# A change to a kernel

A Trainium2 kernel in raw Bass. Each change is traced through the code before it is run; then its result is given, and at the end why.

## The inputs

From the reference program:

~~~python
D_MODEL = 1024
BATCH = 1
SEQ = 256
DEPTH = 1
MIX_WIDTH = D_MODEL
ATT_HEADS = 8
ATT_HEAD_DIM = 64
ATT_W = ATT_HEADS * ATT_HEAD_DIM
ROPE_DIM = ATT_HEAD_DIM // 4
ROPE_THETA = 500000.0
MOBA_BLOCK = 256
MOBA_TOPK = 3
Q_BLOCK = 64
MLSTM_HEADS = 4
MLSTM_QK_DIM = 64
MLSTM_V_DIM = 128
ML_QK_W = MLSTM_HEADS * MLSTM_QK_DIM
ML_V_W = MLSTM_HEADS * MLSTM_V_DIM
MLSTM_CHUNK = 64
D_FF = 4 * D_MODEL
EPS = 1e-6
IN_SPLITS = (ATT_W, ATT_W, ATT_W, ML_QK_W, ML_QK_W, ML_V_W, ML_V_W, MLSTM_HEADS, MLSTM_HEADS)
IN_WIDTH = 3 * ATT_W + 2 * ML_QK_W + 2 * ML_V_W + 2 * MLSTM_HEADS
DEPTH_2 = 2
ATTN_HEADS = 4
HEAD_DIM = 64
ATTN_W = ATTN_HEADS * 2 * HEAD_DIM
ROT_DIM = HEAD_DIM // 4
Q_BLOCK_2 = 128
CONV_W = 512
CONV_K = 31
D_FF_2 = ((int(math.ceil(8 * D_MODEL / 3)) + 255) // 256) * 256
N_BRANCH = 2
Q_OFF = 0
K_OFF = Q_OFF + ATTN_W
V_OFF = K_OFF + ATTN_W
C_OFF = V_OFF + ATTN_W
G_OFF = C_OFF + 2 * CONV_W
N_IN = G_OFF + N_BRANCH * D_MODEL
N_MOD = 6
def setup_inputs(seed=0):
    out = dict(first_inputs(seed))
    for name, value in second_inputs(seed + 1).items():
        if name != "x":
            out[name + "_2"] = value
    return out
def setup_inputs(seed=0):
    import zlib
    import numpy as np
    out = dict(_drawn_inputs(seed))
    spreads = {}
    factors = {'b_igate': 28.357,
     'g_mlstm_out': 3.505,
     'g_mix_post': 3.405,
     'g_mlp_pre': 4.018,
     'g_mlp_post': 4.231,
     'ada_b_2': 3.423,
     'norm1_g_2': 8.0,
     'lambda_q1_2': 6.925,
     'lambda_k1_2': 5.012,
     'subln_g_2': 38.71,
     'dw_conv_b_2': 25.402,
     'conv_ln_g_2': 45.947,
     'conv_ln_b_2': 43.769,
     'norm2_g_2': 8.0,
     'final_g_2': 32.152,
     'lambda_q2_2': 2.698}
    for name, (base, spread) in spreads.items():
        noise = np.random.default_rng([zlib.crc32(name.encode()), seed]).standard_normal(out[name].shape)
        drawn = base * np.exp(spread * noise) if base else spread * noise
        out[name] = __import__('jax').numpy.asarray(drawn.astype(out[name].dtype))
    for name, factor in factors.items():
        out[name] = (out[name] * factor).astype(out[name].dtype)
    return out
~~~

## The kernel

This version passes the check below. Parts that the changes do not touch are left out, as marked.

~~~python
from contextlib import ExitStack
import numpy as np
import concourse.bass as bass
from concourse import mybir
F32 = mybir.dt.float32
F32R = mybir.dt.float32r
I32 = mybir.dt.int32
ALU = mybir.AluOpType
ACT = mybir.ActivationFunctionType
AX = mybir.AxisListType
P = 128
S = 256
# ... lines 13 to 16 left out
GT = GF // P
# ... lines 18 to 24 left out
ATTN_HEADS = 4
# ... lines 26 to 28 left out
UNITS = 8
# ... lines 30 to 35 left out
ADA_W = D
ADA_T = ADA_W // P
ADA_GROUPS = MODS // ADA_T
ADA_RING = 3
ADA_P = KD
LAMBDA_INIT = [0.8 - 0.6 * float(np.exp(-0.3 * l)) for l in range(LAYERS)]
# ... lines 42 to 52 left out
    half = QK // 8
# ... lines 54 to 79 left out
class Own:
    def __init__(self, eng, sem, steps):
        self.eng, self.sem, self.steps, self.n, self.last = eng, sem, steps, Tally(), None
# ... lines 83 to 87 left out
    def settle(self):
        self.eng.wait_ge(self.sem(self.last[0]), self.last[1])
def plan(t):
    chunks, groups = [], {}
    def group(name, w, cols, tiles, start=0):
        _, ids = groups.setdefault(name, (len(groups), []))
        for k in range(start, tiles, CK):
# ... lines 95 to 97 left out
            for lo, n in cols:
# ... lines 99 to 126 left out
    return chunks, groups
def two_blocks(nc, t, consts, out):
    chunks, groups = plan(t)
    NCH = len(chunks)
    first = {name: ids[0] for name, (_, ids) in groups.items()}
    pieces = LAYERS * ADA_GROUPS * ADA_P
    stages = [(range(groups[("out", 0)][1][1], first[(0, "in", 3)]), 5, lambda c: 1.0 if c < first[("down", 0)] else 1.15)]
# ... lines 134 to 160 left out
    for name, (_, ids) in groups.items():
# ... lines 162 to 164 left out
    with ExitStack() as ctx:
        def sb(name, shape, dt=F32, on=ctx):
            return on.enter_context(nc.sbuf_tensor(name, shape, dt))
# ... lines 168 to 170 left out
        def sem(name):
            if name not in sems:
                sems[name] = nc.alloc_semaphore(name)
            return sems[name]
# ... lines 175 to 188 left out
        rstd = sb("rstd", [P, 2, S])
# ... lines 190 to 195 left out
        cols = sb("cols", [P, 40])
        small = sb("small", [P, 24])
# ... lines 198 to 206 left out
        mo = sb("mo", [P, 4, S], on=mixA)
        wg = sb("wg", [P, KD, F0 + MH], on=mixA)
        att = ExitStack()
        att_hi = sb("att_hi", [P, 4, S], F32R, on=att)
        att_lo = sb("att_lo", [P, 4, S], F32R, on=att)
        att.close()
        hng = sb("hng", [P, KD, S], on=mixA)
        gbias = sb("gbias", [F0 + MH, 1], on=mixA)
        gate = sb("gate", [4, 8, S], on=mixA)
        acol = sb("acol", [P, TT, 4], on=mixA)
        start = ExitStack()
        rows = sb("rows", [P, P], on=start)
        adab = sb("adab", [P, P], on=start)
        cwr = sb("cwr", [P, LAYERS, GF], on=start)
        posi = sb("posi", [1, 2 * S], I32, on=start)
        posf = sb("posf", [1, 2 * S], on=start)
        start.close()
        sA = sb("sA", [P, 2, 3 * P], on=mixA)
        pA = sb("pA", [P, 2, 3 * P], on=mixA)
        ptA = sb("ptA", [P, 2, 3 * P], on=mixA)
        bcA = sb("bcA", [P, 2, 2 * S], on=mixA)
        emA = sb("emA", [P, 2, S], on=mixA)
        hmA = sb("hmA", [P, 2, S], on=mixA)
        lamr = sb("lamr", [1, LAYERS * 2, 2, QK], on=mixA)
        lamp = sb("lamp", [1, LAYERS * 2, QK], on=mixA)
        lams = sb("lams", [1, 16], on=mixA)
        mixA.close()
        mixB = ExitStack()
        qk2 = sb("qk2", [P, KD, S], on=mixB)
        v2 = sb("v2", [P, TT, GF], on=mixB)
        gates = sb("gates", [P, 16, S], on=mixB)
        cu = sb("cu", [P, GT, S + TAPS - 1], on=mixB)
        cacc = sb("cacc", [P, GT, S], on=mixB)
        csq = sb("csq", [P, GT, S], on=mixB)
        on = sb("on", [P, GT, S], on=mixB)
# ... lines 242 to 248 stand in the diff
        last.close()
        u_hi = sb("u_hi", [P, 32, S], F32R)
        u_lo = sb("u_lo", [P, 32, S], F32R)
        outf = ada_raw[:, 0:2].rearrange("p a (t s) -> p (a t) s", s=S)
        ident = cst[:, C_ID:C_ID + P]
        rot = cst[:, C_ROT:C_ROT + P]
        ones = cst[:, C_ONE:C_ONE + P]
        def pcols(name):
            at, _, tiles = pack[name]
            return parT[:, at:at + tiles]
        def banks(name):
            g = groups[name][0]
            return mm[:, 2 * (g % 2):2 * (g % 2) + 2, :]
        def tile_of(src, f):
            return src[:, f // 2, (f % 2) * S:(f % 2) * S + S]
        def freed(name):
            g = groups[name][0]
            return f"group_free{g % 2}", g // 2 + 1
        fill_at = {0: 0, MH: 1}
        ahead_of_norm = [("out", 1), ("down", 1)] + [(l, stage, 1) for l in range(LAYERS) for stage in ("out", "down")]
        todoA = [(("in", 2), 1)] + [(("in", g), j) for g in (3, 4, 5) for j in range(2)]
        def todoB(l):
            return [((l, "in", g), j) for g in (5, 6, 7, 8) for j in range(2)]
        def out_chunks(l):
            return sorted(groups[(l, "out", 0)][1] + groups[(l, "out", 1)][1])
        filled, heads_at = Tally(), []
        block = ctx.enter_context(nc.Block())
        @block.sync
        def _(sp):
            sp.dma_start(cst[:, 0:C_ADD], consts[:, 0:C_ADD]).then_inc(sem("squares_loaded"), 16)
            for half in range(2):
                f = slice(half * D // 2, (half + 1) * D // 2)
                for tt in range(TT):
                    sp.dma_start(xin[:, tt, f], t["x"][0, tt * P:tt * P + P, f]).then_inc(sem(f"x_loaded{half}"), 16)
            sp.dma_start(posi[0:1, 0:S], t["positions"]).then_inc(sem("pos_loaded"), 16)
            sp.dma_start(posi[0:1, S:2 * S], t["positions_2"]).then_inc(sem("pos_loaded"), 16)
            j = 0
            for c, (nk, parts) in enumerate(chunks):
                while j < pieces and ada_pos[j] + 3 == c:
# ... lines 288 to 290 left out
                    src = t["ada_w_2"][i // ADA_GROUPS, k * P:(k + 1) * P, i % ADA_GROUPS * ADA_W:(i % ADA_GROUPS + 1) * ADA_W]
                    sp.dma_start(ada_raw[:, j % ADA_RING, :], src).then_inc(sem(f"ada_loaded{j % ADA_RING}"), 16)
# ... lines 293 to 300 left out
                for at, w, src in parts:
                    sp.dma_start(raw[:, c % RING, 0:nk, at:at + w], src).then_inc(sem(f"raw_loaded{c % RING}"), 16)
            for i in range(4):
                kh, tt = i // TT, i % TT
                sp.wait_ge(sem(f"out_ready{kh}"), tt + 1)
                f = slice(kh * GF, kh * GF + GF)
# ... lines 307 to 309 left out
        def _(pe):
# ... lines 311 to 317 left out
            def full(ins, i):
                ins.then_inc(sem(f"bank{i}_full"), 1)
                filled(i)
            def wait(name, by=1):
                pe.wait_ge(sem(name), n(name, by))
# ... lines 323 to 327 left out
            def tile_products(b0, slot, kk, k, tiles, acts, ends, which=range(3)):
                pairs = products(slot, acts)
                for f in tiles:
                    o = mm[:, b0 + f // 2, (f % 2) * S:(f % 2) * S + S]
                    fs = slice(f * P, f * P + P)
# ... lines 333 to 337 left out
            def begin(name, j):
                g, ids = groups[name]
# ... lines 340 to 346 left out
            def chunk(name, j, *acts, token_major=False, ready=None, per=1):
                g, ids = groups[name]
# ... lines 349 to 352 left out
                for kk in range(nk):
# ... lines 354 to 363 left out
                    if token_major:
                        for tt in range(TT):
                            tok = slice(tt * P, tt * P + P)
# ... lines 367 to 387 left out
            def product(name, *acts, **kw):
                for j in range(len(groups[name][1])):
# ... lines 390 to 418 left out
            def scores(qk, u):
                b = bank(0)
                r = slice(QK * (u % 2), QK * (u % 2) + QK)
# ... lines 422 to 468 left out
            pe.wait_ge(sem(freed(("in", 0))[0]), freed(("in", 0))[1])
            rope(qk1, "q")
            chunk(("in", 1), 1, act_hi, act_lo)
            pe.wait_ge(sem(freed(("in", 1))[0]), freed(("in", 1))[1])
# ... lines 473 to 483 left out
            for i in range(UNITS + 1):
# ... lines 485 to 487 left out
                if i + 1 < UNITS:
                    scores(qk1, i + 1)
                if i < UNITS:
                    turn(pA[:, i % 2, :])
                u = i - 1
                if u == 0:
                    pe.wait_ge(sem(freed(("in", 2))[0]), freed(("in", 2))[1])
# ... lines 495 to 501 left out
            for g in (3, 4):
                pe.wait_ge(sem(freed(("in", g))[0]), freed(("in", g))[1])
            def m_scores(h):
                full(pe.matmul(bank(1)[:], ident[0:4, h:h + 1].to_broadcast([4, P]), gate[:, 2:4, :], start=True, stop=True), 1)
                b = bank(0)
                r = slice(QK * (h % 2), QK * (h % 2) + QK)
# ... lines 508 to 510 left out
            def m_sums(h):
# ... lines 512 to 514 left out
                f = slice(h * P, (h + 1) * P)
# ... lines 516 to 528 left out
                    head_squares()
            for half in range(2):
                chunk(("out", half), 1, act_hi, act_lo, ready=None if half else "act_ready")
            for late in (True, False):
                if late:
                    sum_squares_late(((6, 7),))
                else:
                    sum_squares()
                keep_warm()
            for g in range(8):
                product(("up", g), act_hi, act_lo, ready="norm_ready" if g == 0 else None)
            product(("down", 0), u_hi, u_lo, ready="u_ready", per=4)
            product(("down", 1), u_hi, u_lo)
            for late in (True, False):
                if late:
                    sum_squares_late(((6, 7),))
                else:
                    sum_squares()
                keep_warm()
            for l in range(LAYERS):
                product((l, "in", 3), act_hi, act_lo, ready="norm_ready")
                for g in (4, 0):
                    product((l, "in", g), act_hi, act_lo)
                chunk((l, "in", 1), 0, act_hi, act_lo)
                pe.wait_ge(sem(freed((l, "in", 0))[0]), freed((l, "in", 0))[1])
                rope(qk2, "q")
                chunk((l, "in", 1), 1, act_hi, act_lo)
                chunk((l, "in", 2), 0, act_hi, act_lo, token_major=True)
                pe.wait_ge(sem(freed((l, "in", 1))[0]), freed((l, "in", 1))[1])
                rope(qk2, "k")
                chunk((l, "in", 2), 1, act_hi, act_lo, token_major=True)
                wait("rope_done", 4)
                scores(qk2, 0)
                def heads_out(half, ks):
                    name = (l, "attn", half)
# ... lines 564 to 572 stand in the diff
                def mean_of(src, i):
                    b = bank(i)
                    for k in range(GT):
                        ins = pe.matmul(b[:, 0:S], ones, src[:, k, :], start=(k == 0), stop=(k == GT - 1))
                    full(ins, i)
                for i in range(UNITS):
                    chunk(*todoB(l)[i], act_hi, act_lo)
                    if i + 1 < UNITS:
                        scores(qk2, i + 1)
                    if i % 2 == 0 and i >= 2:
                        if i == 2:
                            pe.wait_ge(sem(freed((l, "in", 2))[0]), freed((l, "in", 2))[1])
                        apply_v(ptB, v2, (i // 2 - 1) * P, P, 0, True)
                        heads_at.append(filled.seen(2))
                    if i % 2 == 1:
                        turn(pB[:, 1, :])
                    if i % 2 == 1 and i >= 3:
                        head_squares()
                heads_out(0, (0, 1))
                apply_v(ptB, v2, (ATTN_HEADS - 1) * P, P, 0, True)
                heads_at.append(filled.seen(2))
                wait("conv_done", GT)
                mean_of(cacc, 2)
                heads_out(0, (2,))
                head_squares()
                heads_out(1, (0,))
                wait("csq_ready")
                mean_of(csq, "a")
                heads_out(1, (1, 2))
                heads_out(0, (3,))
                heads_out(1, (3,))
                for half in range(2):
                    chunk((l, "conv", half), 0, csq, ready=None if half else "uc_ready")
                for j in range(2):
                    for half in range(2):
# ... lines 608 to 625 left out
            for j in range(len(groups[last_product][1])):
# ... lines 627 to 633 left out
                if tiles != (0, 1):
                    wait("sq_ready")
                for k in tiles:
                    for tt in range(TT):
                        ins = pe.matmul(pa[:, tt:tt + 1], sq[:, k, tt * P:tt * P + P], ones[:, 0:1], start=(k == 0 and tt == 0),
                                        stop=(k == KD - 1), skip_group_check=True)
            full(ins, "a")
            turn_output(1, (1, "a"))
        @block.scalar
        def _(act):
            a = Own(act, sem, "act_step")
            n = Tally()
            def wait(name, by=1):
                act.wait_ge(sem(name), n(name, by))
            def full(i):
                wait(f"bank{i}_full")
                return pa if i == "a" else pv[i]
            def split(c):
                if c >= NCH or whole[c]:
                    return
                act.wait_ge(sem(f"raw_loaded{c % RING}"), landed[c])
                if c >= RING:
                    act.wait_ge(sem("mm_done"), c - RING + 1)
                nk = chunks[c][0]
                a(act.activation(hi[:, c % RING, 0:nk, :], raw[:, c % RING, 0:nk, :], ACT.Copy), "hi_done")
            def steps(name):
                for c in groups[name][1]:
                    split(c + LEAD)
            def complete(name):
                act.wait_ge(sem("mm_done"), groups[name][1][-1] + 1)
                return banks(name)
            def evacuate(name, dst, func=ACT.Copy, scale=1.0):
                a(act.activation(dst, complete(name), func, scale=scale), *freed(name))
            loaded = [None]
            def log_tables():
# ... lines 669 to 674 stand in the diff
            def rstd_from(width, eps, slot, n=S):
                log_tables()
                b = full("a")
                a(act.activation(rstd[:, slot, 0:n], b[:, 0:n], ACT.Ln, scale=1.0 / width, bias=small[:, eps:eps + 1]), "banka_free")
                a.settle()
                a(act.activation(rstd[:, slot, 0:n], rstd[:, slot, 0:n], ACT.Exp, scale=-0.5), "rstd_ready")
            def squares_of_x(ready="x_ready"):
                log_tables()
                for pair in range(KD // 2):
                    wait(ready)
                    k = slice(2 * pair, 2 * pair + 2)
                    a(act.activation(sq[:, k, :], x[:, k, :], ACT.Square), "sq_ready")
            def squares_late(name):
                log_tables()
                for k in (slice(0, 2), slice(2, 4), slice(4, 6), slice(6, 7), slice(7, 8)):
                    if k.stop < KD:
                        wait("x_ready")
                    else:
                        act.wait_ge(sem(freed(name)[0]), freed(name)[1])
                    a(act.activation(sq[:, k, :], x[:, k, :], ACT.Square), "sq_ready")
            def high_of_norm(src, shift=None):
                for k in range(KD):
                    wait("hf_ready")
                    bias = shift[:, k:k + 1] if shift is not None else 0.0
                    a(act.activation(act_hi[:, k, :], src(k), ACT.Identity, bias=bias), "norm_hi_ready")
            def high(src, dst, ready, done, scale=1.0):
                wait(ready)
                a(act.activation(dst, src, ACT.Copy, scale=scale), done)
            def exps(u, s, p):
                wait("max_ready")
                i = u % 2
                for q, (lo_, hi_) in enumerate(((0, P), (P, 3 * P))):
                    a(act.activation(p[:, i, lo_:hi_], s[:, i, lo_:hi_], ACT.Exp, scale=-1.0, bias=small[:, 2 + 2 * i + q:3 + 2 * i + q],
                                     accum_out=small[:, 6 + 2 * i + q:7 + 2 * i + q]), "exp_done")
            def take_turned(pt):
                a(act.activation(pt, full(1)[:, 0:3 * P], ACT.Copy), "bank1_free")
# ... lines 711 to 717 left out
            rstd_from(D, 0, 0)
# ... lines 719 to 722 left out
            a(act.activation(ca[:, 0, :], pcols("c"), ACT.Exp, scale=-1.0), "c_exp_ready")
            wait("lam_dots_ready")
            a(act.activation(lams[0:1, 4:8], lams[0:1, 0:4], ACT.Exp), "lam_exps_ready")
            steps(("in", 0))
            evacuate(("in", 0), qk1[:, 0:4, :])
            split(groups[("in", 1)][1][0] + LEAD)
            wait("angles_ready")
            a(act.activation(tabs[:, :, :], tabs[:, :, :], other(ACT.Sin)), "tables_ready")
            split(groups[("in", 1)][1][1] + LEAD)
            evacuate(("in", 1), qk1[:, 4:8, :])
            log_tables()
            split(groups[("in", 2)][1][0] + LEAD)
            exps(0, sA, pA)
            wait("gates_biased")
            a(act.activation(gate[:, 2, :], gate[:, 1, :], ACT.Abs))
            a.settle()
            a(act.activation(gate[:, 2, :], gate[:, 2, :], ACT.Exp, scale=-1.0))
            a.settle()
            a(act.activation(gate[:, 2, :], gate[:, 2, :], ACT.Ln, bias=1.0), "softplus_ready")
            for i in range(UNITS + 1):
                if i < len(todoA):
                    name, j = todoA[i]
                    split(groups[name][1][j] + LEAD)
                if i + 1 < UNITS:
                    exps(i + 1, sA, pA)
                if i < UNITS:
                    take_turned(ptA[:, i % 2, :])
                if i < len(todoA) and j == 1:
                    if name[1] == 2:
                        evacuate(name, v1[:, :, :])
                    elif name[1] == 3:
                        evacuate(name, mqk[:, :, :])
                    elif name[1] == 4:
                        evacuate(name, mv[:, :, :])
# ... lines 757 to 759 left out
            def m_exps(h):
                a(act.activation(bcA[:, h % 2, :], full(1)[:], ACT.Copy), "bank1_free")
                wait("mexp_arg_ready")
                a(act.activation(sA[:, h % 2, :], sA[:, h % 2, :], ACT.Exp), "mexp_done")
                if h >= 2:
                    act.wait_ge(sem("hm_ready"), h - 1)
                a(act.activation(emA[:, h % 2, :], bcA[:, h % 2, S:2 * S], ACT.Exp), "mexp_done")
            def m_norm(h):
                wait("hm_ready")
                a(act.activation(sq[:, 0, :], hmA[:, h % 2, :], ACT.Square), "hsq_ready")
                rstd_from(P, 0, h % 2)
                high(hf[:, h % 2, :], act_hi[:, 4 + h, :], "of_ready", "act_hi_ready")
            m_exps(0)
            evacuate(("in", 5), mo[:, :, :], other(ACT.Tanh), 0.5)
            for h in range(MH + 1):
                if h in fill_at:
                    split(groups[("out", fill_at[h])][1][0] + LEAD)
                if h + 1 < MH:
                    m_exps(h + 1)
                if h:
                    m_norm(h - 1)
            def post_norm(stage):
                log_tables()
                src = complete((stage, 0))
                for b in range(2):
                    a(act.activation(sq[:, 2 * b:2 * b + 2, :], src[:, b, :].rearrange("p (a s) -> p a s", a=2), ACT.Square), "sq_ready")
                wait("half_done")
                src = banks((stage, 1))
                for b in range(2):
                    if b:
                        complete((stage, 1))
                    a(act.activation(sq[:, 4 + 2 * b:6 + 2 * b, :], src[:, b, :].rearrange("p (a s) -> p a s", a=2), ACT.Square), "sq_ready")
                rstd_from(D, 0, 0)
            for c in groups[("out", 0)][1][1:] + groups[("out", 1)][1][1:]:
                split(c + LEAD)
            post_norm("out")
            squares_of_x()
            rstd_from(D, 0, 1)
            high_of_norm(lambda k: hf[:, k % 4, :])
            for g in range(8):
                steps(("up", g))
                if g:
                    act.wait_ge(sem("u_ready"), g)
                a(act.activation(sq[:, 0:4, :], complete(("up", g)), ACT.Relu), *freed(("up", g)))
                a.settle()
                a(act.activation(sq[:, 4:8, :], sq[:, 0:4, :], ACT.Square))
                a.settle()
                a(act.activation(u_hi[:, 4 * g:4 * g + 4, :], sq[:, 4:8, :], ACT.Copy), "u_hi_ready")
            steps(("down", 0))
            steps(("down", 1))
            post_norm("down")
            for l in range(LAYERS):
                if l == 0:
# ... lines 813 to 860 stand in the diff
                    a(act.activation(csq[:, k, :], cacc[:, k, :], other(ACT.Silu), bias=pcols(("lnb", l))[:, k:k + 1]), "uc_ready")
                for half in range(2):
                    steps((l, "conv", half))
                    for pair in (2 * half, 2 * half + 1):
                        k = slice(2 * pair, 2 * pair + 2)
                        high(gates[:, k, :], act_hi[:, k, :], "mixed_ready", "mixed_hi_ready", scale=0.5)
                for c in out_chunks(l):
                    split(c + LEAD)
                squares_late((l, "out", 1))
                rstd_from(D, 0, 0)
                high_of_norm(lambda k: hf[:, k % 4, :], shift=modT[:, l * MODS + 3 * KD:l * MODS + 4 * KD])
                for g in range(11):
                    steps((l, "ffn", g))
                    a(act.activation(sq[:, 0:2, :], complete((l, "ffn", g))[:, 0, :], other(ACT.Silu)), "silu_gate_ready")
                    high(sq[:, 4:6, :], u_hi[:, 2 * g:2 * g + 2, :], "u_f32_ready", "u_hi_ready")
                for half in range(2):
                    steps((l, "down", half))
                squares_late((l, "down", 1))
            rstd_from(D, 0, 1, TT)
            a.settle()
            for tt, i in enumerate((1, "a")):
                a(act.activation(outt[:, tt, GF:], full(i)[:], ACT.Copy, scale=rstd[:, 1, tt:tt + 1]), "out_ready1")
        @block.gpsimd
        def _(pool):
            p = Own(pool, sem, "pool_step")
            for r, ap, tiles in list(pack.values())[1::2]:
                pool.dma_start(rows[r:r + tiles, :], ap.rearrange("(r p) -> r p", p=P)).then_inc(sem("more_params_loaded"), 16)
            pairs = lamr[:].rearrange("o (l c) i d -> o l c i d", c=2)
            for i, name in enumerate(("lambda_q1_2", "lambda_k1_2", "lambda_q2_2", "lambda_k2_2")):
                for l in range(LAYERS):
                    pool.dma_start(pairs[0:1, l, i // 2, i % 2, :], t[name][l:l + 1, :]).then_inc(sem("lam_loaded"), 16)
            p(pool.memset(wg[:, :, :], 0.0))
            p.settle()
            for r, col, bias in ((0, 3072, "b_igate"), (F0, 3072 + MH, "b_fgate")):
                pool.dma_start(wg[:, :, r:r + MH], t["w_in"][0, :, col:col + MH].rearrange("(k p) f -> p k f", p=P)).then_inc(sem("gate_weights_loaded"), 16)
                pool.dma_start(gbias[r:r + MH, :], t[bias].rearrange("o h -> h o")).then_inc(sem("gate_weights_loaded"), 16)
        @block.vector
        def _(dve):
            v = Own(dve, sem, "dve_step")
            n = Tally()
            def wait(name, by=1):
                dve.wait_ge(sem(name), n(name, by))
            def full(i):
                wait(f"bank{i}_full")
                return pv[i]
            def link(ins, name=None, value=None):
                v(ins, name, value)
                v.settle()
# ... lines 909 to 915 left out
            def ada_columns(c):
# ... lines 917 to 919 left out
                mc = slice(l * MODS + q * ADA_T, l * MODS + (q + 1) * ADA_T)
                link(dve.tensor_tensor(modT[:, mc], full(2)[:, 0:ADA_T], adabT[:, mc], ALU.add), "bank2_free")
# ... lines 922 to 931 left out
            def advance(c):
                split(c + LEAD)
                ada_columns(c - 1)
                for j in range(pieces):
                    if ada_pos[j] == c:
                        ada_piece(j)
            def steps(name):
                for c in groups[name][1]:
                    advance(c)
            def complete(name):
                dve.wait_ge(sem("mm_done"), groups[name][1][-1] + 1)
                return banks(name)
            def low(src, d_hi, d_lo, hi_done, done, scale=None, shift=None):
                wait(hi_done)
                h = d_hi.bitcast(F32)
                if scale is not None:
                    ins = dve.scalar_tensor_tensor(out=d_lo, in0=src, scalar=scale, in1=h, op0=ALU.mult, op1=ALU.subtract)
                elif shift is not None:
                    ins = dve.scalar_tensor_tensor(out=d_lo, in0=src, scalar=shift, in1=h, op0=ALU.add, op1=ALU.subtract)
                else:
                    ins = dve.tensor_tensor(d_lo, src, h, ALU.subtract)
                v(ins, done)
            def normalise(gain, slot, dst, shift=None):
                wait("rstd_ready")
# ... lines 956 to 958 left out
                for k in range(KD):
                    if k >= 4:
                        v.settle()
                    v(dve.scalar_tensor_tensor(out=dst(k), in0=x[:, k, :], scalar=gain[:, k:k + 1], in1=rstd[:, slot, :],
# ... lines 963 to 967 left out
                v.settle()
            def conv_work(l):
                for j, k in [(j, 2 * part + a) for part in range(2) for j in range(TAPS) for a in range(2)]:
                    w = convw[:, GT * l + k, j:j + 1]
                    src = cu[:, k, j:j + S]
                    name = "conv_done" if j == TAPS - 1 else f"conv_step{k}"
                    if j == 0:
                        v(dve.tensor_scalar(cacc[:, k, :], src, w, pcols(("convb", l))[:, k:k + 1], ALU.mult, ALU.add), name)
                    else:
                        dve.wait_ge(sem(f"conv_step{k}"), v.n.seen(f"conv_step{k}"))
                        v(dve.scalar_tensor_tensor(out=cacc[:, k, :], in0=src, scalar=w, in1=cacc[:, k, :], op0=ALU.mult, op1=ALU.add), name)
                    yield
            def softmax_max(u, s):
                b = full(0)
                i = u % 2
                for q, (lo_, hi_) in enumerate(((0, P), (P, 3 * P))):
                    v(dve.tensor_tensor_reduce(out=s[:, i, lo_:hi_], in0=b[:, lo_:hi_], in1=cst[:, C_ADD + lo_:C_ADD + hi_], scale=-SCALE,
                                               scalar=FAR, op0=ALU.add, op1=ALU.min, accum_out=small[:, 2 + 2 * i + q:3 + 2 * i + q]),
                      "bank0_free" if q else None)
                v.settle()
                dve.sem_inc(sem("max_ready"), 1)
            def rope(qk, blk, names="qk"):
                for j in [j for j in range(4) if "qqkk"[j] in names]:
# ... lines 991 to 993 left out
                    k = slice(2 * j, 2 * j + 2)
# ... lines 995 to 1009 left out
            v(dve.memset(small[:, 0:1], EPS))
            v(dve.memset(small[:, 1:2], EPS_SUB), "eps_ready")
            for j in range(4):
# ... lines 1013 to 1015 left out
                v.settle()
# ... lines 1017 to 1034 left out
            v(dve.tensor_scalar(cols[:, 32:36], pcols("g_mlstm"), 0.5, None, ALU.mult))
            for l in range(LAYERS):
                v(dve.tensor_scalar(cols[:, 36 + l:37 + l], pcols(("subln", l)), 1.0 - LAMBDA_INIT[l], None, ALU.mult))
            steps(("in", 0))
            v(dve.tensor_scalar(convw[:], full(2)[:, 0:32 * LAYERS * GT].rearrange("p (i j) -> p i j", j=32)[:, :, 0:TAPS], 0.5, None, ALU.mult), "bank2_free")
# ... lines 1040 to 1049 left out
            advance(groups[("in", 1)][1][0])
            wait("tables_ready")
            rope(qk1, 0, "q")
            advance(groups[("in", 1)][1][1])
            rope(qk1, 0, "k")
            advance(groups[("in", 2)][1][0])
            link(dve.tensor_copy(nlam[:], full(2)[:, 0:LAYERS]), "bank2_free")
# ... lines 1057 to 1064 left out
            def probs(u, p):
                i = u % 2
                wait("exp_done", 2)
                r = small[:, 14 + 2 * i:16 + 2 * i]
                link(dve.reciprocal(r, small[:, 6 + 2 * i:8 + 2 * i]))
                v(dve.tensor_scalar(p[:, i, 0:P], p[:, i, 0:P], r[:, 0:1], None, ALU.mult))
                v(dve.tensor_scalar(p[:, i, P:3 * P], p[:, i, P:3 * P], r[:, 1:2], None, ALU.mult), "probs_ready")
            def low_of_heads(h):
                low(hf[:, h % 2, :], att_hi[:, h, :], att_lo[:, h, :], "act_hi_ready", "act_ready")
                v.settle()
# ... lines 1075 to 1078 left out
            v(dve.tensor_scalar(gate[:, 1, :], b[F0:F0 + MH, 0:S], gbias[F0:F0 + MH, :], None, ALU.add), "bank2_free")
            v.settle()
            dve.sem_inc(sem("gates_biased"), 1)
            link(dve.memset(gate[:, 7, :], 0.0))
            for i in range(UNITS + 1):
                if i < UNITS:
# ... lines 1085 to 1087 left out
                if i < len(todoA):
                    name, j = todoA[i]
                    advance(groups[name][1][j])
                if i + 1 < UNITS:
# ... lines 1092 to 1094 left out
                if i >= 2 and i % 2 == 0:
                    h = i // 2 - 1
                    v(dve.tensor_copy(hf[:, h % 2, :], full(2)[:, 0:S]), "bank2_free")
                    v.settle()
                    dve.sem_inc(sem("of_ready"), 1)
            low_of_heads(UNITS // 2 - 1)
            link(dve.tensor_copy(acol[:].rearrange("p t h -> p (t h)"), full(0)[:, 0:8]), "bank0_free")
            def m_args(h):
                dve.wait_ge(sem("bank1_free"), UNITS + h + 1)
# ... lines 1104 to 1113 left out
            def m_out(h):
# ... lines 1115 to 1120 left out
                link(dve.tensor_tensor(hmA[:, i, :], b[:, 0:S], d, ALU.mult), "bank2_free")
                dve.sem_inc(sem("hm_ready"), 1)
            def m_final(h):
                i = h % 2
                wait("rstd_ready")
                link(dve.scalar_tensor_tensor(out=hf[:, 2 + i, :], in0=hmA[:, i, :], scalar=cols[:, 32 + h:33 + h], in1=rstd[:, i, :],
                                              op0=ALU.mult, op1=ALU.mult))
                dve.wait_ge(sem(freed(("in", 5))[0]), freed(("in", 5))[1])
                v(dve.scalar_tensor_tensor(out=hf[:, i, :], in0=mo[:, h, :], scalar=1.0, in1=hf[:, 2 + i, :], op0=ALU.add, op1=ALU.mult), "of_ready", MH + h + 1)
                low(hf[:, i, :], act_hi[:, 4 + h, :], act_lo[:, 4 + h, :], "act_hi_ready", "act_ready")
                v.settle()
            m_args(0)
            m_weights(0)
            for h in range(MH + 1):
                if h in fill_at:
                    split(groups[("out", fill_at[h])][1][0] + LEAD)
# ... lines 1137 to 1147 left out
            def post_norm(stage, gain):
                add_squares(2)
                wait("rstd_ready")
                n("half_done")
                n("sq_ready", 4)
                for pair in range(KD // 2):
                    name = (stage, pair // 2)
                    src = complete(name)
                    for a in range(2):
                        k = 2 * pair + a
                        f = k % GT
                        ins = dve.scalar_tensor_tensor(out=hf[:, f, :], in0=tile_of(src, f), scalar=gain[:, k:k + 1], in1=rstd[:, 0, :],
                                                       op0=ALU.mult, op1=ALU.mult)
                        v(ins, *(freed(name) if f == GT - 1 else ()))
                    v.settle()
                    k, f = slice(2 * pair, 2 * pair + 2), slice(2 * (pair % 2), 2 * (pair % 2) + 2)
                    link(dve.tensor_tensor(x[:, k, :], x[:, k, :], hf[:, f, :], ALU.add), "x_ready")
            for c in groups[("out", 0)][1][1:] + groups[("out", 1)][1][1:]:
                advance(c)
            post_norm("out", pcols("g_mix_post"))
            normalise(pcols("g_mlp_pre"), 1, lambda k: hf[:, k % 4, :])
            for g in range(8):
                steps(("up", g))
                k = slice(4 * g, 4 * g + 4)
                low(sq[:, 4:8, :], u_hi[:, k, :], u_lo[:, k, :], "u_hi_ready", "u_ready")
                v.settle()
# ... lines 1174 to 1176 left out
            def update(name, half, gain):
                src = banks(name)
                for f in range(GT):
# ... lines 1180 to 1187 left out
                    ins = dve.scalar_tensor_tensor(out=x[:, k, :], in0=tile_of(src, f), scalar=gain[:, k:k + 1], in1=x[:, k, :],
                                                   op0=ALU.mult, op1=ALU.add)
                    v(ins, *(freed(name) if f == GT - 1 else ("x_ready",) if half and f == 2 else ()))
                    if f % 2 and not (half and f == 3):
                        v.settle()
                        dve.sem_inc(sem("x_ready"), 1)
            for l in range(LAYERS):
                mod = [modT[:, l * MODS + i * KD:l * MODS + (i + 1) * KD] for i in range(6)]
                gain1, gate1, gain2, gate2 = (cols[:, 8 * i:8 * i + 8] for i in range(4))
                v(dve.scalar_tensor_tensor(out=gain1, in0=mod[1], scalar=1.0, in1=pcols(("norm1", l)), op0=ALU.add, op1=ALU.mult))
                link(dve.tensor_scalar(gate1, mod[2], 1.0, None, ALU.add))
                normalise(gain1, 1, lambda k: hf[:, k % 4, :], shift=mod[0])
                steps((l, "in", 3))
                link(dve.memset(cu[:, :, 0:TAPS - 1], 0.0))
                conv = conv_work(l)
                def gated(part):
                    name, value = freed((l, "in", 3 + part))
                    dve.wait_ge(sem(name), value)
                    k = slice(2 * part, 2 * part + 2)
                    u = cu[:, k, TAPS - 1:]
                    link(dve.scalar_tensor_tensor(out=u, in0=csq[:, k, :], scalar=1.0, in1=u, op0=ALU.add, op1=ALU.mult))
                def taps(count):
                    for _ in range(count):
                        next(conv, None)
                for i, c in enumerate(sum((groups[(l, "in", g)][1] for g in (4, 0, 1, 2)), [])):
                    if i in (5, 7):
                        rope(qk2, 1, "q" if i == 5 else "k")
                    advance(c)
                    if i == 0:
                        gated(0)
                    taps(TAPS_AT_IN[i])
                    if i == 2:
                        gated(1)
                softmax_max(0, sB)
                def probs2(i):
                    c = i % 2
                    wait("exp_done", 2)
                    r = small[:, 14 + 2 * c:16 + 2 * c]
                    link(dve.reciprocal(r, small[:, 6 + 2 * c:8 + 2 * c]), None if c else "r_ready")
                    if c:
                        link(dve.tensor_scalar(r, r, nlam[:, l:l + 1], None, ALU.mult))
                        wait("first_scaled", 2)
                        for q, (lo_, hi_) in enumerate(((0, P), (P, 3 * P))):
# ... lines 1231 to 1239 stand in the diff
                    g = gates[:, at:at + 4, :]
                    link(dve.scalar_tensor_tensor(out=g, in0=g, scalar=1.0, in1=complete((l, branch, half)).rearrange("p b (a s) -> p (b a) s", a=2),
# ... lines 1242 to 1263 stand in the diff
                                               op0=ALU.mult, op1=ALU.mult), "ln_ready")
                for half in range(2):
                    gate_branch("attn", half)
                for half in range(2):
                    steps((l, "conv", half))
                    gate_branch("conv", half)
                    for pair in (2 * half, 2 * half + 1):
                        k = slice(2 * pair, 2 * pair + 2)
                        v(dve.tensor_tensor(gates[:, k, :], gates[:, k, :], gates[:, 8 + k.start:8 + k.stop, :], ALU.add), "mixed_ready")
                    for pair in (2 * half, 2 * half + 1):
                        k = slice(2 * pair, 2 * pair + 2)
                        low(gates[:, k, :], act_hi[:, k, :], act_lo[:, k, :], "mixed_hi_ready", "mixed_split", scale=0.5)
                for c in out_chunks(l)[:-1]:
                    advance(c)
                update((l, "out", 0), 0, gate1)
                update((l, "out", 1), 1, gate1)
                advance(out_chunks(l)[-1])
                link(dve.scalar_tensor_tensor(out=gain2, in0=mod[4], scalar=1.0, in1=pcols(("norm2", l)), op0=ALU.add, op1=ALU.mult))
                normalise(gain2, 0, lambda k: hf[:, k % 4, :], shift=mod[3])
                for g in range(11):
                    steps((l, "ffn", g))
                    src = complete((l, "ffn", g))
                    wait("silu_gate_ready")
                    link(dve.tensor_tensor(sq[:, 4:6, :], sq[:, 0:2, :], src[:, 1, :].rearrange("p (a s) -> p a s", a=2), ALU.mult), *freed((l, "ffn", g)))
                    dve.sem_inc(sem("u_f32_ready"), 1)
                    k = slice(2 * g, 2 * g + 2)
                    low(sq[:, 4:6, :], u_hi[:, k, :], u_lo[:, k, :], "u_hi_ready", "u_ready")
                    v.settle()
                link(dve.tensor_scalar(gate2, mod[5], 1.0, None, ALU.add))
                for half in range(2):
                    ids = groups[(l, "down", half)][1]
                    for c in ids[:len(ids) - half]:
                        advance(c)
                    update((l, "down", half), half, gate2)
                    if half:
                        v.settle()
                        advance(ids[-1])
# ... lines 1301 to 1303 left out
            wait("rstd_ready")
            for tt in range(TT):
                v(dve.tensor_scalar(outt[:, tt, 0:GF], full(2 * tt)[:], rstd[:, 1, tt:tt + 1], None, ALU.mult), "out_ready0")
# ... lines 1307 to 1329 left out
~~~

## The check

Each version is built for the chip and then run in the instruction-level simulator with its race detector on. The run must end, and the outputs must be finite and agree with the reference within bounds. A version can fail by a data race, a semaphore race, a deadlock, NaN or inf, wrong values, a read of memory that it has not written, or a refusal by the build. The simulator fills memory that was never written with NaN and refuses most reads of bytes that still belong to an earlier tile. The race detector takes semaphore waits and drains, with what follows from them, as order. Queue order serves between TensorE's matmuls and transposes, except in the row-tile case below; on another engine it does not order a compute instruction's write after an earlier compute instruction's read, whatever the distance. It also counts as data races, when nothing orders them, two engines on one PSUM bank and 32-partition quadrant, reads included; two matmuls from different row tiles of one tiling mode into one bank and quadrant; and two Pool instructions in which different Q7 cores both read or both write the same 16 partitions, the cores being counted from each operand's start partition. A wait on an engine's compute instruction covers its earlier compute instructions. Most reads of SBUF or PSUM bytes last written under another tensor's name are refused, padding included.

## Change 1, to the kernel above

~~~diff
--- before.py
+++ after.py
@@ -242,7 +242,7 @@
         sB = sb("sB", [P, 2, 3 * P], on=mixB)
         pB = sb("pB", [P, 2, 3 * P], on=mixB)
         ptB = sb("ptB", [P, 3 * P], on=mixB)
-        oB = sb("oB", [P, 2, S], on=mixB)
+        hs = sb("hs", [P, ATTN_HEADS, S], on=mixB)
         mixB.close()
         last = ExitStack()
         outt = sb("outt", [P, TT, D], on=last)
@@ -564,9 +564,9 @@
                     g, ids = groups[name]
                     if 0 in ks:
                         begin(name, 0)
+                    if half == 0:
+                        wait("o_ready")
                     for k in ks:
-                        if half == 0:
-                            wait("o_ready")
                         ins = tile_products(2 * (g % 2), ids[0] % RING, k, k, range(GT), (on,), k == GT - 1)
                     if GT - 1 in ks:
                         ins.then_inc(sem("mm_done"), 1)
@@ -669,6 +669,10 @@
                 if loaded[0] != "log":
                     act.preload_act_table_set("natural_log_exp_and_others")
                 loaded[0] = "log"
+            def exp_tables():
+                if loaded[0] != "exp":
+                    act.preload_act_table_set("exp_and_others")
+                loaded[0] = "exp"
             def other(func):
                 loaded[0] = None
                 return func
@@ -813,48 +817,57 @@
                     squares_of_x()
                 rstd_from(D, 0, 1)
                 high_of_norm(lambda k: hf[:, k % 4, :], shift=modT[:, l * MODS:l * MODS + KD])
+                exp_tables()
                 for part in range(2):
                     name, k = (l, "in", 3 + part), slice(2 * part, 2 * part + 2)
                     steps(name)
                     src = complete(name)
                     a(act.activation(cu[:, k, TAPS - 1:], src[:, 0, :].rearrange("p (a s) -> p a s", a=2), ACT.Copy))
-                    a(act.activation(csq[:, k, :], src[:, 1, :].rearrange("p (a s) -> p a s", a=2), other(ACT.Tanh), scale=0.5), *freed(name))
+                    a(act.activation(csq[:, k, :], src[:, 1, :].rearrange("p (a s) -> p a s", a=2), ACT.Tanh, scale=0.5), *freed(name))
                 for g in (0, 1):
                     steps((l, "in", g))
                     evacuate((l, "in", g), qk2[:, 4 * g:4 * g + 4, :])
                 steps((l, "in", 2))
                 evacuate((l, "in", 2), v2[:, :, :])
-                exps(0, sB, pB)
                 def head_of(h):
                     b = pv[2]
                     act.wait_ge(sem("bank2_full"), heads_at[l * ATTN_HEADS + h])
                     a(act.activation(sq[:, 0, :], b[:, 0:S], ACT.Square), "hsq_ready")
-                    if h >= 2:
-                        act.wait_ge(sem("o_ready"), l * ATTN_HEADS + h - 1)
-                    a(act.activation(oB[:, h % 2, :], b[:, 0:S], ACT.Copy), "bank2_free")
+                    a(act.activation(on[:, h, :], b[:, 0:S], ACT.Copy), "bank2_free")
+                def head_sum(h):
+                    a(act.activation(hs[:, h, :], full("a")[:, 0:S], ACT.Copy), "banka_free")
+                def heads_rstd(h, src, name):
+                    a.settle()
+                    log_tables()
+                    a(act.activation(hs[:, h, :], src, ACT.Ln, scale=1.0 / P, bias=small[:, 1:2]), name)
+                    a.settle()
+                    a(act.activation(hs[:, h, :], hs[:, h, :], ACT.Exp, scale=-0.5), "heads_ready")
                 for i in range(UNITS):
                     name, j = todoB(l)[i]
+                    exps(i, sB, pB)
+                    if i % 2 == 0 and i >= 2:
+                        take_turned(ptB[:])
                     split(groups[name][1][j] + LEAD)
                     if i % 2 == 0:
                         wait("r_ready")
                         for q, (lo_, hi_) in enumerate(((0, P), (P, 3 * P))):
                             a(act.activation(pB[:, 0, lo_:hi_], pB[:, 0, lo_:hi_], ACT.Copy, scale=small[:, 14 + q:15 + q]), "first_scaled")
-                    if i + 1 < UNITS:
-                        exps(i + 1, sB, pB)
+                    if i % 2 == 1 and i >= 3:
+                        head_of((i - 3) // 2)
                     if i % 2 == 0 and i >= 2:
-                        head_of(i // 2 - 1)
-                    if i % 2 == 1:
-                        take_turned(ptB[:])
-                    if i % 2 == 1 and i >= 3:
-                        rstd_from(P, 1, (i - 3) // 2 % 2)
-                    if j == 1:
-                        g = name[2] - 5
-                        evacuate(name, gates[:, 4 * g:4 * g + 4, :], other(ACT.Tanh), 0.5)
-                        log_tables()
+                        g = i // 2 - 1
+                        evacuate((l, "in", 5 + g), gates[:, 4 * g:4 * g + 4, :], ACT.Tanh, 0.5)
+                    if i % 2 == 0 and i >= 4:
+                        head_sum(i // 2 - 2)
+                heads_rstd(slice(0, 2), hs[:, 0:2, :], None)
+                take_turned(ptB[:])
+                heads_rstd(2, full("a")[:, 0:S], "banka_free")
+                exp_tables()
+                evacuate((l, "in", 8), gates[:, 12:16, :], ACT.Tanh, 0.5)
                 head_of(ATTN_HEADS - 1)
                 wait("centred")
                 a(act.activation(csq[:, :, :], cacc[:, :, :], ACT.Square), "csq_ready")
-                rstd_from(P, 1, (ATTN_HEADS - 1) % 2)
+                heads_rstd(3, full("a")[:, 0:S], "banka_free")
                 rstd_from(GF, 1, 0)
                 for k in range(GT):
                     wait("ln_ready")
@@ -1231,9 +1244,9 @@
                             pc = pB[:, c, lo_:hi_]
                             v(dve.scalar_tensor_tensor(out=pc, in0=pc, scalar=r[:, q:q + 1], in1=pB[:, 0, lo_:hi_], op0=ALU.mult, op1=ALU.add),
                               "probs_ready" if q else None)
-                def head_normed(h):
-                    wait("rstd_ready")
-                    v(dve.scalar_tensor_tensor(out=on[:, h, :], in0=oB[:, h % 2, :], scalar=cols[:, 36 + l:37 + l], in1=rstd[:, h % 2, :],
+                def heads_normed(h):
+                    wait("heads_ready")
+                    v(dve.scalar_tensor_tensor(out=on[:, h, :], in0=on[:, h, :], scalar=cols[:, 36 + l:37 + l], in1=hs[:, h, :],
                                                op0=ALU.mult, op1=ALU.mult), "o_ready")
                 def gate_branch(branch, half):
                     at = (8 if branch == "conv" else 0) + 4 * half
@@ -1242,22 +1255,21 @@
                                                   op0=ALU.add, op1=ALU.mult), *freed((l, branch, half)))
                 for i in range(UNITS):
                     name, j = todoB(l)[i]
-                    advance(groups[name][1][j])
                     count = TAPS_IN_UNIT[i]
                     taps(count // 2)
                     probs2(i)
+                    advance(groups[name][1][j])
                     taps(count - count // 2)
                     if i + 1 < UNITS:
                         softmax_max(i + 1, sB)
-                    if i % 2 == 0 and i >= 4:
-                        head_normed(i // 2 - 2)
                 taps(GT * TAPS)
-                head_normed(2)
+                heads_normed(slice(0, 2))
+                heads_normed(2)
                 n("bank2_full", ATTN_HEADS)
                 v.n("bank2_free", ATTN_HEADS)
                 link(dve.tensor_scalar(hf[:, 2, :], full(2)[:, 0:S], 1.0 / GF, None, ALU.mult), "bank2_free")
                 link(dve.tensor_tensor(cacc[:], cacc[:], hf[:, 2:3, :].to_broadcast([P, GT, S]), ALU.subtract), "centred")
-                head_normed(3)
+                heads_normed(3)
                 wait("rstd_ready")
                 for k in range(GT):
                     v(dve.scalar_tensor_tensor(out=cacc[:, k, :], in0=cacc[:, k, :], scalar=pcols(("lng", l))[:, k:k + 1], in1=rstd[:, 0, :],
~~~

### Trace

1. Hunks, in order.
 - `oB` [P,2,S] becomes `hs` [P,4,S], 2048 to 4096 bytes per partition.
 - PE `heads_out` waits `o_ready` once per call instead of once per head.
 - `exp_tables()` is added.
 - ScalarE unit loop: `exps(i)` opens the trip, `take_turned` moves to even trips and `head_of` to odd ones. `on[:, h]` receives the raw head. Square sums go from bank a to `hs`. The rstd of heads 0 and 1 is taken together after the loop, under `heads_ready`. The gate tanh comes later.
 - VectorE: `head_normed` becomes `heads_normed`, in place on `on`. `advance` moves after `probs2`. Three norm calls replace four.

2. Space. `mixB` per partition: qk2 8192, v2 4096, gates 16384, cu 4·286·4 = 4576, cacc, csq and on 4096 each, sB and pB 3072 each, ptB 1536, hs 4096; 57312 in all. `u_hi` and `u_lo` are allocated after the closes and take 65536, so growth of 2048 stays under an existing peak. Each `hs[:, h]` is written before it is read: by `head_sum` for 0 and 1, by the Ln for 2 and 3.

3. `o_ready` counts. VectorE increments for `slice(0, 2)`, 2 and 3: three. PE waits in `heads_out(0, (0, 1))`, `(0, (2,))` and `(0, (3,))`: three. The old ScalarE wait on it left together with `oB`. Balanced.

4. `heads_ready`: three increments by the Exp, three VectorE waits. The four per-head `rstd_ready` increments and their four waits both go, leaving the GF one. Bank a: `head_sum` 0 and 1, Ln 2, Ln 3 and GF give five `full("a")`, and each frees the bank. Balanced.

5. Does the unit loop deadlock? At i=0 `exps(0)` needs `softmax_max(0)`, before the VectorE loop. `wait("r_ready")` needs `probs2(0)`, which needs only that exp. `exps(1)` follows `softmax_max(1)`, after `probs2(0)`. At i=2 `take_turned` needs the turn of PE trip 1, which needs `probs2(1)`, fed by `exps(1)` and the scaling of trip 0. At i=3 `head_of(0)` needs `apply_v` of PE trip 2, fed by that `take_turned`. At i=4 `head_sum(0)` needs `head_squares` of PE trip 3, fed by `hsq_ready` at i=3. At i=7 `head_of(2)` needs PE trip 6. No cycle shows; LEAD and RING stand in omitted lines.

6. Group banks. ("in",5) is evacuated at i=2, 6 at i=4, 7 at i=6, and 8 after the loop. Each wait on `mm_done` concerns chunks PE issued a trip earlier. By the two-bank rotation, 7 begins at PE trip 4 behind the freeing of 5, and 8 at trip 6 behind 6. No stall.

7. Buffer reuse. Could `take_turned` at i=4 overwrite `ptB` under `apply_v` of head 0? `head_of(0)` at i=3 has waited for that product's `bank2_full`. `exps(3)` rewrites `pB[:, 1]` after the `bank1_full` wait at i=2. `exps(2)` rewrites `pB[:, 0]` after `max_ready`, issued behind `probs2(1)` and a `v.settle()`. `sq[:, 0, :]` at i=5 follows `full("a")` at i=4. These close.

8. In-place `on`: `head_of(h)` writes it, and VectorE waits a later ScalarE Exp, which covers the earlier copy. [P,2,S] operands with a [P,1] scalar in SBUF are legal for VectorE.

9. Now the read in `heads_rstd(slice(0, 2), hs[:, 0:2, :], None)`. Its Ln reads `hs[:, 1, :]`, written by `head_sum(1)` at i=6 on the same engine. The Trainium skill's VectorE page measures same-engine reads returning stale data with no semaphore, including a ScalarE accumulator output used as the next `scale`; its PSUM page calls ScalarE's queue strict FIFO, which is issue order. So does the leading `a.settle()` order it? `settle` is `self.eng.wait_ge(self.sem(self.last[0]), self.last[1])`, so what matters is the last instruction passed to `a`.

10. ScalarE after `head_sum(1)`: `exps(7)` ("exp_done"), possibly a split ("hi_done"), then `head_of(2)`, whose last call is `a(act.activation(on[:, h, :], b[:, 0:S], ACT.Copy), "bank2_free")`. Trip 7 is odd, so no evacuation or `head_sum` follows. Hence `last[0]` is `bank2_free`.

11. What is `last[1]`? `Own.__init__` gives each engine its own `Tally()`; the body of `__call__` is omitted. The printed uses show the rule: a shared semaphore needs an explicit value (`"of_ready", MH + h + 1`, `*freed(name)`) or a correction such as `v.n("bank2_free", ATTN_HEADS)`, which credits ScalarE's increments to VectorE's tally. No printed line credits VectorE's increments to `a.n`. ScalarE's own printed `bank2_free` increments are only those of `head_of`, so layer 0 gives 3 here.

12. Is that 3 already met? VectorE incremented `bank2_free` for `convw`, for `nlam`, for the gate bias, for the head copies in phase A (i = 2, 4, 6, 8) and in `m_out`, well over 3, all long before. The wait passes at once and proves nothing about `head_of(2)` or `head_sum(1)`.

13. Could another chain order `head_sum(1)` before the Ln? Its `banka_free` is awaited by `head_squares` of PE trip 7, whose `bank{a}_full` ScalarE awaits only at `heads_rstd(2, ...)`, later. `exps(7)` waits on `softmax_max(7)`, fed by ScalarE's earlier exp and scaling work. `head_of(2)` waits on `apply_v` of PE trip 6, fed by `take_turned` at i=6, which precedes `head_sum(1)` in that trip. A split waits for loads and older matmuls. None contains `head_sum(1)`. By contrast `head_sum(0)` is covered: PE trip 5 waited on it before trip 6 filled bank 2. `log_tables()` loads a table in between, but no printed line makes that load an order for the detector.

14. Why the code before the change avoided this: after `head_of` it settled only after another named instruction, the Ln with `banka_free`, which only ScalarE increments in the printed lines. The new `a.settle()` is the first directly behind `bank2_free`. The settle in `heads_rstd(2)` stands behind `bank1_free`, also ScalarE's alone in the printed lines, and the one in `heads_rstd(3)` behind `csq_ready`. Those close.

15. Tables: `exp_and_others` holds exp and tanh per the Trainium skill's activation page, and the Ln paths call `log_tables()` first. The tail has no cycle: `heads_normed(slice(0, 2))` feeds `heads_out(0, (0, 1))`, then `apply_v` 3, `head_of(3)`, the mean, `centred`, and `heads_rstd(3)`.

16. Weighing: counts, reuse, space and progress close. The one open place is the Ln read of `hs[:, 1, :]` after `head_sum(1)`, guarded by a settle on a semaphore shared with VectorE at a value met long before. The forecast is a data race in SBUF on ScalarE; the doubt left is the unseen body of `Own.__call__` and any tally correction in omitted lines.

Verdict before the run: it fails with a data race (chance of passing: 23 in 100).

### Result

The version failed with a data race.

~~~text
RaceCondition: Single-core race (core 0)
READ(hs) without proper synchronization with prior op WRITE(hs) which is Activation instruction #266, but this READ is only synchronized with Activation instructions through #262.
Prior Instruction I-9823 : ACT Activation wait:S[banka_full]>=11 out=[dt.float32@hs_set+256:[[1024, 128], [1, 256]]] in=[dt.float32@pa_set:[[512, 128], [1, 256]], 0, 1, 0] func=ActivationFunctionType.Copy  update:S[banka_free]++1
Current Instruction I-9832 : ACT Activation out=[dt.float32@hs_set:[[1024, 128], [1, 512]]] in=[dt.float32@hs_set:[[1024, 128], [1, 512]], dt.float32@small_set+1:[[24, 128], [1, 1]], 0.0078125, 0] func=ActivationFunctionType.Ln  update:S[act_step]++1
~~~

## Trying a fix

Steps 9 to 12 found this fault. The current READ is the Ln of `heads_rstd(slice(0, 2), ...)`; the prior WRITE, #266, is `head_sum(1)` at `hs_set+256`, updating `banka_free`. Settling directly behind that copy supplies ScalarE's own count; #262 is likely the `take_turned` of step 13's chain.

~~~diff
--- before.py
+++ after.py
@@ -837,6 +837,6 @@
                 def head_sum(h):
                     a(act.activation(hs[:, h, :], full("a")[:, 0:S], ACT.Copy), "banka_free")
+                    a.settle()
                 def heads_rstd(h, src, name):
-                    a.settle()
                     log_tables()
                     a(act.activation(hs[:, h, :], src, ACT.Ln, scale=1.0 / P, bias=small[:, 1:2]), name)
~~~

Behind `head_sum`, `last` names `banka_free`, which the printed lines show only ScalarE incrementing and on which `rstd_from` already settles. The wait covers both copies before the Ln. The calls for heads 2 and 3 read PSUM after `full("a")`, so they lose no needed wait. No count or space changes, and the copy depends on nothing later. The risk is a second fault hidden behind this one, in the moved `advance` or the later layer. Chance of passing: 82 in 100.

The patched version passed the check.

The run confirms the added settle; the patched version was not run on a chip. The patch cures the fault, since the wait now needs `head_sum(1)`'s own increment. The settle at i=4 is more than step 13 needs. One wait on a saved `a.last` behind the loop would do. The try's reading of #262 rests on unprinted bodies; no run tested the removed settle alone.

## Why change 1 failed

The deciding rule comes from the code and the check: a wait orders a compute instruction only if the awaited value cannot be reached without its increment, that of a later compute instruction or drain of its engine, or that of an instruction issued behind a wait or drain that covers it, and queue order on ScalarE does not serve between a write and a later read. Before the change the settle stood behind the Ln on `banka_free`, which only ScalarE raises in the printed lines.

On a chip harm is unlikely, not run: activations and a table switch, which the skill pages give a drain, lie between write and read.

The trace in hindsight. The forecast was right, and by the real cause. Steps 9 to 13 decided it and hold. One detail of step 11 is not borne out: in the printed lines only VectorE raises `of_ready`, four times by `dve.sem_inc` outside its tally, so the explicit value there is not for a semaphore shared between engines; `*freed(name)` is the fitting example.

Step 11 inferred the tally from uses, because the body of `__call__` is left out; the race supports it. Step 13 rested on unprinted PE bodies for `head_squares` and `apply_v`; the message fits its chain if ScalarE makes no split at i=6. No second fault was named, and the patched version's pass settles the counts, space and progress for the simulator.

To carry over. When a change adds a settle that waits on the engine's last increment, check which semaphore that increment was on: if another engine also raises it, the recorded value must be one that the other engine's increments cannot make up without this one, or the wait can pass before the instruction has finished.
